# A change to a kernel

A Trainium2 kernel in raw Bass. Each change is traced through the code before it is run; then its result is given, and at the end why.

## The inputs

From the reference program:

~~~python
D_MODEL = 1024
BATCH = 1
SEQ = 256
DEPTH = 1
D_MIX = D_MODEL
D_POOL = D_MIX // 2
D_ATTN = D_MIX - D_POOL
POOL_WINDOWS = (2, 4, 8, 16)
N_POOL_GROUPS = len(POOL_WINDOWS)
POOL_GROUP_DIM = D_POOL // N_POOL_GROUPS
HEAD_DIM = 64
N_HEADS = D_ATTN // HEAD_DIM
DILATION_PAIRS = ((128, 1), (512, 4), (2048, 16))
Q_BLOCK = 128
D_PROJ_IN = D_POOL + 3 * D_ATTN
D_FF = 2816
N_MOD = 9
EPS = 1e-6
DEPTH_2 = 2
N_MIXERS = 2
N_HEADS_2 = D_MODEL // HEAD_DIM
MIX_WIDTH = N_HEADS_2 * HEAD_DIM
N_KV_A = max(1, N_HEADS_2 // 8)
N_KV_B = max(1, N_HEADS_2 // 4)
WINDOW = 128
MOBA_BLOCK = 256
MOBA_TOPK = 3
MOBA_Q_CHUNK = 16
ROPE_THETA = 10000.0
NORM_EPS = 1e-5
NEG = -1e30
N_LAYERS_A = (DEPTH_2 + 1) // 2
N_LAYERS_B = DEPTH_2 // 2
IN_A = 2 * MIX_WIDTH + 2 * N_KV_A * HEAD_DIM
IN_B = 2 * MIX_WIDTH + 2 * N_KV_B * HEAD_DIM
_drawn_inputs = setup_inputs
def setup_inputs(seed=0):
    out = dict(first_inputs(seed))
    for name, value in second_inputs(seed + 1).items():
        if name != "x":
            out[name + "_2"] = value
    return out
def setup_inputs(seed=0):
    import zlib
    import numpy as np
    out = dict(_drawn_inputs(seed))
    spreads = {}
    factors = {'b_ada': 2.69,
     'g_ffn1': 7.367,
     'g_mix': 4.872,
     'pool_scale': 5.284,
     'g_ffn2': 7.279,
     'norm_g_2': 8.0,
     'sinks_a_2': 5.317,
     'final_g_2': 2.943}
    for name, (base, spread) in spreads.items():
        noise = np.random.default_rng([zlib.crc32(name.encode()), seed]).standard_normal(out[name].shape)
        drawn = base * np.exp(spread * noise) if base else spread * noise
        out[name] = jnp.asarray(drawn.astype(out[name].dtype))
    for name, factor in factors.items():
        out[name] = (out[name] * factor).astype(out[name].dtype)
    return out
~~~

## The kernel

This version passes the check below. Parts that the changes do not touch are left out, as marked.

~~~python
from contextlib import ExitStack
import numpy as np
import concourse.bass as bass
from concourse import mybir
F32 = mybir.dt.float32
F32R = mybir.dt.float32r
ALU = mybir.AluOpType
ACT = mybir.ActivationFunctionType
AX_X = mybir.AxisListType.X
P = 128
S = 256
D = 1024
DC = D // P
F = 2816
UC = 256
UNIT = DC * UC
FB = F // UC
NS = 3
HD = 64
NEG = -1e30
EPS1, EPS2 = 1e-6, 1e-5
SCALE = HD ** -0.5
MOD_UNITS = 9 * D // UC
MOD_START = 2 * D // UC
SW = 384
C_IDENT, C_ROT, C_DIST, C_MULT, C_WIN, C_CAUSAL = 0, 128, 256, 640, 1024, 1408
C_COS, C_SIN, C_COUNT, C_END = 1792, 2048, 2304, 2368
def shape_constants():
    out = np.zeros((P, C_END), np.float32)
    out[:, C_IDENT:C_IDENT + P] = np.eye(P)
    for m in range(P):
        if m % HD < HD // 2:
            out[m + HD // 2, C_ROT + m] = -1.0
        else:
            out[m - HD // 2, C_ROT + m] = 1.0
    q = np.arange(P)[:, None]
    d = np.concatenate([q - np.arange(P)[None], P + q - np.arange(S)[None]], axis=1)
    out[:, C_DIST:C_DIST + SW] = np.maximum(d, 0)
    times = (d <= 128).astype(int) + (d % 4 == 0) + (d % 16 == 0)
    times = np.where(d >= 0, times, 0)
    out[:, C_MULT:C_MULT + SW] = np.where(times > 0, np.log(np.maximum(times, 1)), NEG)
    out[:, C_WIN:C_WIN + SW] = np.where((d >= 0) & (d < 128), 0.0, NEG)
    out[:, C_CAUSAL:C_CAUSAL + SW] = np.where(d >= 0, 0.0, NEG)
    inv = np.float32(10000.0) ** (-np.arange(0, HD, 2, dtype=np.float32) / np.float32(HD))
    ang = np.arange(S, dtype=np.float32)[None] * inv.astype(np.float32)[np.arange(P) % (HD // 2)][:, None]
    out[:, C_COS:C_COS + S] = np.cos(ang)
    out[:, C_SIN:C_SIN + S] = np.sin(ang)
    for g in range(4):
        w = 2 ** (g + 1)
        out[:, C_COUNT + 16 * g:C_COUNT + 16 * (g + 1)] = w / np.minimum(np.arange(16) + 1, w)
    return out
MIX_NORM = {"pool": 1, "window": 4, "causal": 5}
def mixer_plan():
    u, p, r, h, g, y, z = 3 * FB, 0, 0, 0, 0, 0, 0
    mods = MOD_START
    plans = {}
    for name in ("pool", "window", "causal"):
        steps = []
# ... lines 59 to 65 stand in the diff
            order += ["ROTK", "ROTQ", "Z0", "SC0"]
            for i in range(1, 4):
                order += [f"Q{i}", f"TPV{i - 1}", "ROTQ", f"Z{i}", f"SC{i}"]
            order += ["OUTA", "TPV3", "OUTB", "OUT1", "OUT2", "OUT3"]
        for what in order:
            kind, i = what.rstrip("0123456789"), what.lstrip("ABCDEFGHIJKLMNOPQRSTUVWXYZ")
            i = int(i) if i else 0
            st = dict(kind=kind, i=i, mixer=name)
            if kind in ("U", "K", "V", "KV", "Q", "Z", "W"):
                st.update(job=True, p=p, first=p == first_job)
                if kind == "Q":
                    q = p
                p += 1
                st["zs"] = z if kind == "Z" and i else 0
                z += kind == "Z"
                if kind == "W":
                    st["y"] = y
                    y += 1
                else:
                    st["u"] = u
                    u += 1
            elif kind in ("ROTK", "ROTQ"):
                st.update(r=r, p=p - 1 if kind == "ROTQ" else first_job)
                r += 1
            elif kind == "SC":
                st.update(h=h, local=h - first_head, rots=r, mods=mods, q=q)
                h += 4
            elif kind == "MOD":
                st["h"] = h
                mods = 22
            elif kind == "TPV":
                st.update(h=first_head + 4 * i, g=g, y=y, local=4 * i)
                g += 2
                y += 2
            elif kind in ("OUTA", "OUTB", "OUT"):
                st["u"] = u
                st["first_y"] = first_y
                if kind != "OUTA":
                    u += 1
            st["jobs"] = p
            st["zs_all"] = z
            steps.append(st)
        for st, after in zip(steps, steps[1:]):
            st["next"] = after
        if name == "pool":
            u += 3 * FB
        plans[name] = steps
    assert u == 3 * FB + 12 + 3 * FB + 13 + 14
    return plans, u
PLANS, UNITS = mixer_plan()
BY_ROWS = range(20, 32)
ADA_SLOT = {a: 1 if 9 <= a < 20 else a % 2 for a in range(MOD_START, MOD_UNITS)}
ADA_SLOT.update({a: (0, 2, 1)[(a - 20) % 3] for a in BY_ROWS})
def macc_slot(a):
    return a % 2 if a in BY_ROWS else ADA_SLOT[a]
def ada_landings(a):
    return 16 * sum(ADA_SLOT[n] == ADA_SLOT[a] for n in range(MOD_START, a + 1))
def products(a):
    return sum(n not in BY_ROWS for n in range(MOD_START, a + 1))
def slot_before(a):
    return max([n for n in range(MOD_START, a) if ADA_SLOT[n] == ADA_SLOT[a]], default=-1)
START_ORDER = (4, 0, 5, 1, 6, 2, 7, 3)
# ... lines 128 to 130 left out
def build(nc, x, c, w_ada, b_ada, g_ffn1, w1_gate, w1_up, w1_down, g_mix, w_in, w_pool, pool_scale, w_out,
          g_ffn2, w2_gate, w2_up, w2_down, g_final, norm_g_2, w_in_a_2, sinks_a_2, w_in_b_2, w_out_2,
          final_g_2, shape_consts, out):
    with ExitStack() as ctx:
# ... lines 135 to 138 left out
        raw = sb("raw", [P, NS, UNIT])
        whi = sb("whi", [P, NS, UNIT], F32R)
        wlo = sb("wlo", [P, NS, UNIT], F32R)
# ... lines 142 to 178 left out
        tiny = sb("tiny", [P, 4])
        junk = sb("junk", [P, 8])
# ... lines 181 to 215 left out
        landed = [sem(f"landed{s}") for s in range(NS)]
# ... lines 217 to 290 left out
        first_col = {"pool": dict(U=0, Q=512, K=1024, V=1536), "window": dict(Q=0, KV=1024, Z=1280),
                     "causal": dict(Q=0, K=1024, V=1280, Z=1536)}
# ... lines 293 to 295 left out
        def norm_shift(k, m):
            return mod[:, 24 * k + m:24 * k + m + 1] if k < 3 else tiny[:, 2:3]
# ... lines 298 to 302 left out
        def _(sp):
            def load_unit(u, view, add=0, reps=None):
                if u >= NS or reps is not None:
                    sp.wait_ge(lo_done, u - NS + 1 + (3 * reps if reps is not None else 0))
                sp.dma_start(raw[:, u % NS, :].rearrange("p (c n) -> p c n", c=view.shape[1]),
                             view).then_inc(landed[u % NS], 16)
            def load_ada(a, reps=None):
# ... lines 310 to 313 left out
                elif last >= 0:
                    sp.wait_ge(macc_done, last + 1 + (reps if reps is not None else 0))
                elif ADA_SLOT[a] == 2:
# ... lines 317 to 331 left out
            for f in range(2):
                base = FFN_UNIT[f]
                gate, up, down = ffn_w[f]
                if f == 1:
                    load_unit(base, gate[:, :, 0:UC])
# ... lines 337 to 340 left out
                if first:
                    sp.wait_ge(row_done, 6)
                    load_unit(2, gate[:, :, UC:2 * UC])
# ... lines 344 to 348 left out
                for start, end in ((1, 4), (4, FB - 1)) if first else ((0, 4), (4, FB - 1)):
                    with sp.Fori(start, end) as j:
                        u = base + 2
                        load_unit(u, gate[:, :, bass.ds(j * UC + UC, UC)], reps=j)
# ... lines 353 to 360 left out
                    elif end == 4:
# ... lines 362 to 368 left out
                for name in ("pool",) if first else ("window", "causal"):
                    for st in PLANS[name]:
                        if "u" not in st or st["kind"] == "OUTA":
                            continue
                        n = st["i"] if st["kind"] != "OUTB" else 0
                        if st["kind"] in ("OUTB", "OUT"):
# ... lines 375 to 390 left out
        def _(pool):
# ... lines 392 to 409 left out
            nc.gpsimd.memset(cpad[:, :, :], 0.0).then_inc(set_done, 1)
            pool.wait_ge(c_done, 1)
            product(8)
            product(9)
            with pool.Fori(0, FB - 1) as j:
                product(10, reps=j)
            def bias(h):
                if h >= 2:
                    pool.wait_ge(sm_read, h - 1)
                slope = 2.0 ** (-8.0 * (h + 1) / 8)
                link(nc.gpsimd.tensor_scalar(alibi[:, h % 2], consts[:, C_DIST:C_DIST + SW], -slope, None, ALU.mult))
                nc.gpsimd.tensor_tensor(alibi[:, h % 2], alibi[:, h % 2], consts[:, C_MULT:C_MULT + SW],
                                        ALU.add).then_inc(alibi_done, 1)
            def pooling(g):
                src = tmp[:, g]
                own = tmp[:, g, 8:8 + S]
                for i in range(g + 1):
                    to = pw[:, i % 2]
                    link(nc.gpsimd.tensor_tensor(to[:, 8:8 + S], src[:, 8:8 + S], src[:, 8 - 2 ** i:8 - 2 ** i + S],
                                                 ALU.add))
                    src = to
                win = src[:, 8:8 + S]
                link(nc.gpsimd.tensor_scalar(win, win, 1.0 / 2 ** (g + 1), None, ALU.mult))
                link(nc.gpsimd.tensor_tensor(win[:, 0:16], win[:, 0:16],
                                             consts[:, C_COUNT + 16 * g:C_COUNT + 16 * (g + 1)], ALU.mult))
                ins = nc.gpsimd.tensor_tensor(own, win, own, ALU.subtract)
                ins.then_inc(pooled, 1)
                pool.wait_ge(pooled, g + 1)
            add_squares(1)
            pool.wait_ge(tables_in, 16)
            bias(0)
            bias(1)
            pool.wait_ge(hlo_done, FB)
            link(nc.gpsimd.memset(tmp[:, :, 0:8], 0.0))
            for st in PLANS["pool"]:
                if st["kind"] == "U":
                    pool.wait_ge(job_out, st["p"] + 1)
                    pooling(2 * st["i"])
                    pooling(2 * st["i"] + 1)
                elif st["kind"] == "SC":
                    for h in range(max(2, 4 * st["i"]), 4 * st["i"] + 4):
                        bias(h)
            add_squares(2)
            for a in range(32, MOD_UNITS):
                product(a)
            for k in range(3, 6):
                add_squares(k)
        @block.scalar
        def _(act):
            def high(u, reps=None, by=None):
                if u >= UNITS:
                    return
                n = 16 * (u // NS + 1)
                act.wait_ge(landed[u % NS], n + 16 * reps if reps is not None else n)
                nc.scalar.activation(whi[:, u % NS], raw[:, u % NS], ACT.Copy).then_inc(hi_done, 1)
            def squares(k, chunks=range(DC)):
                for m in chunks:
                    act.wait_ge(res_done, DC * k + m + 1)
                    if m >= 4:
                        if k == 0:
                            act.wait_ge(ss_done, m - 3)
# ... lines 471 to 476 stand in the diff
                act.wait_ge(ss_done, DC + 5 * k)
                eps = tiny[:, 0:1] if k <= 3 else tiny[:, 1:2]
                nc.scalar.activation(std[:, :], ss_ps, ACT.Sqrt, bias=eps, scale=1.0 / D).then_inc(std_done, 1)
            def norm_high(k, chunks=range(DC)):
                for m in chunks:
                    act.wait_ge(t_done, DC * tnum[k] + m + 1)
                    nc.scalar.activation(nhi[:, m], tn[:, m % 4], ACT.Identity,
                                         bias=norm_shift(k, m)).then_inc(nhi_done, 1)
            def job(st):
                act.wait_ge(job_done, st["p"] + 1)
                bank = acc[st["p"] % 2]
                pair = bank[:, :].rearrange("p (b n) -> p b n", b=2)
                kind, i, mixer = st["kind"], st["i"], st["mixer"]
                if kind == "U":
                    ins = nc.scalar.activation(tmp[:, 2 * i:2 * i + 2, 8:8 + S], pair, ACT.Copy)
                elif kind == "K":
                    to = kd[:, 2 * i:2 * i + 2] if mixer == "pool" else kraw[:, :, :]
                    ins = nc.scalar.activation(to, pair, ACT.Copy)
                elif kind == "V":
                    ins = nc.scalar.activation(vv[:, :, UC * i:UC * (i + 1)], pair, ACT.Copy)
                elif kind == "KV":
                    nc.scalar.activation(kraw[:, 0], bank[:, 0:S], ACT.Copy)
                    ins = nc.scalar.activation(vv[:, :, 0:P], bank[:, S:2 * S].rearrange("p (b n) -> p b n", b=2),
                                               ACT.Copy)
                elif kind == "Q":
                    ins = nc.scalar.activation(qT[:, :, :] if mixer == "pool" else qraw[:, :, :], pair, ACT.Copy,
                                               scale=SCALE)
                elif kind == "Z":
                    if i:
                        act.wait_ge(og_done, z_pairs[mixer] + 2 * i)
                    ins = nc.scalar.activation(sz[:, :, :], pair, ACT.Tanh, scale=0.5)
                else:
                    if i:
                        act.wait_ge(ylo_done, st["y"])
                    for n in range(2):
# ... lines 512 to 518 stand in the diff
                    nc.scalar.activation(yhi[:, 2 * i:2 * i + 2], kraw[:, :, :], ACT.Copy).then_inc(yhi_done, 1)
                else:
                    high(st["u"] + NS)
            def duplicate(st):
                act.wait_ge(rope_done, st["r"] + 1)
                for half in range(2):
                    for src in range(2):
                        if st["mixer"] == "window":
                            to, of = kd[64 * half:64 * half + 64, src], kraw[64 * src:64 * src + 64, 0]
                        else:
                            to, of = kd[64 * half:64 * half + 64, src::2], kraw[64 * src:64 * src + 64, :]
                        ins = nc.scalar.activation(to, of, ACT.Copy)
                ins.then_inc(kd_done, 1)
            def softmax(st, heads=range(4)):
                for n in heads:
                    h = st["h"] + n
                    s = h % 4
                    act.wait_ge(nm_done, h + 1)
                    if st["mixer"] == "window":
                        head = st["local"] + n
                        nc.scalar.activation(esink[:, s], nm[:, s], ACT.Exp, bias=sinks[:, head:head + 1])
                    for b, (lo, up) in enumerate(((0, P), (P, SW))):
                        ins = nc.scalar.activation(prob[:, s, lo:up], prob[:, s, lo:up], ACT.Exp,
                                                   bias=nm[:, s, b:b + 1], accum_out=den[:, s, b:b + 1])
                    ins.then_inc(ex_done, 1)
            def probabilities(st, n):
                h = st["h"] + n
                act.wait_ge(tp_done, h + 1)
                nc.scalar.activation(probT[:, h % 2], tp[h % 2][:, 0:SW], ACT.Copy).then_inc(pt_done, 1)
            def outputs(st, early):
                if not early:
                    probabilities(st, 0)
                    probabilities(st, 1)
                probabilities(st, 2)
                probabilities(st, 3)
                for n in range(2):
                    g = st["g"] + n
                    act.wait_ge(og_done, g + 1)
                    nc.scalar.activation(yhi[:, y_chunk(st, n)], og[:, g % 2], ACT.Copy).then_inc(yhi_done, 1)
            def mixer(name):
                before = None
                for st in PLANS[name]:
                    if st["kind"] == "Q" and st["next"]["kind"] == "TPV":
                        probabilities(st["next"], 0)
# ... lines 563 to 589 stand in the diff
                            act.wait_ge(fin_mm, j + 1)
                        else:
                            k = MIX_NORM[name] + 1
                            act.wait_ge(delta, DC * RESIDUAL[k] + 2 * j + 2)
                            if j == 0:
                                load_sqrt(k)
                            squares(k, range(2 * j, 2 * j + 2))
                        if j < 3 or name == "causal":
                            high(st["u"] + NS)
                    before = st
            def ffn(f):
                base, n0 = FFN_UNIT[f], FB * f
                done = (FB * 3 - 1) * f
                def silu(i, reps=None):
                    add = reps if reps is not None else 0
                    if n0 + i > 0:
                        act.wait_ge(hid_done, n0 + i + add)
                    nc.scalar.activation(silu_g, sc[0][:, :].rearrange("p (b n) -> p b n", b=2),
                                         ACT.Silu).then_inc(silu_done, 1)
                def hidden_high(i, reps=None, buf=0):
                    act.wait_ge(hid_done, n0 + i + 1 + (reps if reps is not None else 0))
                    nc.scalar.activation(hid_hi[buf][:, :, :], hidden, ACT.Copy).then_inc(hhi_done, 1)
                act.wait_ge(ffn_used, done + 1)
                silu(0)
                high(base + 3)
                act.wait_ge(ffn_used, done + 2)
                high(base + 4)
                hidden_high(0)
                u = base + 2
                with act.Fori(0, FB - 2) as j:
                    act.wait_ge(ffn_used, 3 * j + (done + 3))
                    silu(1, reps=j)
                    high(u + 3, reps=j)
                    act.wait_ge(ffn_used, 3 * j + (done + 4))
                    high(u + 4, reps=j)
                    act.wait_ge(ffn_used, 3 * j + (done + 5))
                    hidden_high(1, reps=j)
                    high(u + 5, reps=j)
                n = FB - 2
                act.wait_ge(ffn_used, 3 * n + done + 3)
                silu(n + 1)
                high(u + 3 * n + 3)
                act.wait_ge(ffn_used, 3 * n + done + 4)
                hidden_high(n + 1, buf=1)
                high(u + 3 * n + 4)
                act.wait_ge(ffn_used, 3 * n + done + 5)
                high(u + 3 * n + 5)
                load_sqrt(FFN_NORM[f] + 1)
                squares(FFN_NORM[f] + 1)
            for at, g in ((8, g_mix), (16, g_ffn2), (32, norm_g_2), (48, pool_scale)):
                rows = g.rearrange("a (k p) -> (a k) p", p=P)
                act.dma_start(rowsB[at:at + rows.shape[0], :], rows).then_inc(rows_in, 16)
            act.dma_start(rowsB[24:32, :], g_final.rearrange("(k p) -> k p", p=P)).then_inc(rows_in, 16)
            act.wait_ge(gains_done, 2)
            act.wait_ge(set_done, 4)
            nc.scalar.activation(cpad[:, :, 0], gainT[:, 52:60], ACT.Silu).then_inc(c_done, 1)
            load_sqrt(0)
            squares(0)
            deviation(0)
            nc.scalar.activation(junk[:, 6:7], tiny[:, 0:1], ACT.Silu)
            norm_high(0, range(0, 6))
            high(0)
            norm_high(0, range(6, 8))
            high(1)
            high(2)
# ... lines 655 to 660 stand in the diff
            norm_high(2)
            high(FFN_UNIT[1] + 2)
            ffn(1)
            deviation(3)
            high(FFN_UNIT[1] + 3 * FB + 2)
# ... lines 666 to 675 stand in the diff
            for j in range(4):
                act.wait_ge(fin_mm, j + 1)
                for b in range(2):
                    ins = nc.scalar.activation((sq, tn)[j // 2][:, 2 * (j % 2) + b],
                                               out_acc["last"][j][:, b * S:(b + 1) * S], ACT.Square,
                                               accum_out=fss[:, b, j:j + 1])
                ins.then_inc(fss_done, 1)
            act.wait_ge(fsum_done, 1)
            nc.scalar.activation(fst[:, 1], fst[:, 0], ACT.Sqrt, bias=tiny[:, 1:2], scale=1.0 / D).then_inc(fstd_done, 1)
        @block.vector
        def _(dve):
            steps = [0]
            def link(ins):
                steps[0] += 1
                ins.then_inc(dve_step, 1)
                dve.wait_ge(dve_step, steps[0])
            def low(u, reps=None):
                if u >= UNITS:
                    return
                dve.wait_ge(hi_done, u + 1 + (3 * reps if reps is not None else 0))
                nc.vector.tensor_tensor(wlo[:, u % NS], raw[:, u % NS], whi[:, u % NS].bitcast(F32),
                                        ALU.subtract).then_inc(lo_done, 1)
            def residual(k, chunks=range(DC)):
                for m in chunks:
                    dve.wait_ge(delta, DC * RESIDUAL[k] + 2 * (m // 2) + 2)
                    bank = acc[m // 2] if k in (1, 3) else out_acc[RESIDUAL[k]][m // 2]
                    upd = bank[:, (m % 2) * S:(m % 2 + 1) * S]
                    if k == 5:
                        ins = nc.vector.tensor_tensor(hT[:, m], upd, hT[:, m], ALU.add)
                    else:
                        gate = mod[:, 40 + m:41 + m] if k == 2 else gate_h[:, k // 2, m:m + 1]
                        ins = nc.vector.scalar_tensor_tensor(out=hT[:, m], in0=upd, scalar=gate, in1=hT[:, m],
                                                             op0=ALU.mult, op1=ALU.add)
                    ins.then_inc(res_done, 1)
            def inverse_deviation(k):
                dve.wait_ge(std_done, k + 1)
                link(nc.vector.reciprocal(rstd[:, :], std[:, :]))
            def normalise(k):
                if k > 0:
                    inverse_deviation(k)
                for m in range(DC + 1):
                    if m < DC:
                        if k == 3:
                            nc.vector.scalar_tensor_tensor(out=hT[:, m], in0=hT[:, m], scalar=norm_gain(k, m),
                                                           in1=rstd[:, :], op0=ALU.mult,
                                                           op1=ALU.mult).then_inc(res_done, 1)
                            continue
                        if m >= 4:
                            dve.wait_ge(nlo_done, DC * tnum[k] + m - 3)
                        nc.vector.scalar_tensor_tensor(out=tn[:, m % 4], in0=hT[:, m], scalar=norm_gain(k, m),
                                                       in1=rstd[:, :], op0=ALU.mult, op1=ALU.mult).then_inc(t_done, 1)
                    if m > 0 and k != 3:
                        n = m - 1
                        dve.wait_ge(nhi_done, DC * tnum[k] + n + 1)
                        nc.vector.scalar_tensor_tensor(out=nlo[:, n], in0=tn[:, n % 4], scalar=norm_shift(k, n),
                                                       in1=nhi[:, n].bitcast(F32), op0=ALU.add,
                                                       op1=ALU.subtract).then_inc(nlo_done, 1)
            def reduce_products(a, reps=None):
                add = reps if reps is not None else 0
                dve.wait_ge(prod_done, products(a) + add)
                slot = macc_slot(a)
                last = max([n for n in range(a) if (n % 2 if n < MOD_START else macc_slot(n)) == slot], default=-1)
# ... lines 738 to 741 left out
            def mod_out(a, count=2, reps=None):
                n = 2 * count
                dve.wait_ge(mod_cols, a + count + (reps if reps is not None else 0))
                late = reps is None and 19 <= a
                ps = (mod3_ps if late and 22 <= a < 30 else mod2_ps if late and a != 32 else mod1_ps)[:, 0:n]
# ... lines 747 to 782 left out
            def job(st):
# ... lines 784 to 788 left out
                elif st["kind"] == "Q" and st["next"]["kind"] in ("TPV", "ROTK") or st["next"]["kind"] == "SC":
                    pass
                else:
                    low(st["u"] + NS)
# ... lines 793 to 809 left out
                nc.vector.tensor_tensor(to, a, b, ALU.add).then_inc(rope_done, 1)
            def masked_max(st, n):
                h = st["h"] + n
                s = h % 4
                dve.wait_ge(sc_done, h + 1)
                if st["mixer"] == "pool":
                    dve.wait_ge(alibi_done, h + 1)
                    mask = alibi[:, h % 2]
                else:
                    at = C_WIN if st["mixer"] == "window" else C_CAUSAL
                    mask = consts[:, at:at + SW]
                for b, (lo, up) in enumerate(((0, P), (P, SW))):
                    ins = nc.vector.tensor_tensor_reduce(out=prob[:, s, lo:up], in0=sc[h % 2][:, lo:up],
                                                         in1=mask[:, lo:up], scale=1.0, scalar=NEG,
                                                         op0=ALU.add, op1=ALU.max, accum_out=mx[:, s, b:b + 1])
                ins.then_inc(sm_read, 1)
                dve.wait_ge(sm_read, h + 1)
                if st["mixer"] == "window":
                    head = st["local"] + n
                    nc.vector.tensor_scalar(nm[:, s], mx[:, s], sinks[:, head:head + 1], -1.0, ALU.max,
                                            ALU.mult).then_inc(nm_done, 1)
                else:
                    nc.vector.tensor_scalar(nm[:, s], mx[:, s], -1.0, None, ALU.mult).then_inc(nm_done, 1)
            def divide(st, n):
                h = st["h"] + n
                s = h % 4
                dve.wait_ge(ex_done, h + 1)
                if st["mixer"] == "window":
                    link(nc.vector.tensor_tensor(den[:, s], den[:, s], esink[:, s], ALU.add))
                link(nc.vector.reciprocal(rden[:, s], den[:, s]))
                for b, (lo, up) in enumerate(((0, P), (P, SW))):
                    ins = nc.vector.tensor_scalar(prob[:, s, lo:up], prob[:, s, lo:up], rden[:, s, b:b + 1], None,
                                                  ALU.mult)
                ins.then_inc(p_done, 1)
            def outputs(st):
                for n in range(2):
                    g = st["g"] + n
                    dve.wait_ge(pv_done, g + 1)
                    dve.wait_ge(ylo_done, st["y"] + n - 1)
                    o = o_ps[n][:, 0:S]
                    if st["mixer"] == "pool":
                        ins = nc.vector.tensor_copy(og[:, g % 2], o)
                    else:
                        ins = nc.vector.scalar_tensor_tensor(out=og[:, g % 2], in0=o, scalar=0.5, in1=sz[:, n],
                                                             op0=ALU.mult, op1=ALU.mult)
                    ins.then_inc(og_done, 1)
                    ch = y_chunk(st, n)
                    dve.wait_ge(yhi_done, st["y"] + n + 1)
                    nc.vector.tensor_tensor(ylo[:, ch], og[:, g % 2], yhi[:, ch].bitcast(F32),
                                            ALU.subtract).then_inc(ylo_done, 1)
            def mixer(name):
                before, query = None, None
                for st in PLANS[name]:
                    kind = st["kind"]
                    if kind == "Q":
                        query = st
                    if st.get("job"):
                        job(st)
                    elif kind in ("ROTK", "ROTQ"):
                        rope(st)
                        if kind == "ROTQ":
                            low(query["u"] + NS)
# ... lines 872 to 881 stand in the diff
                            masked_max(st, 2)
                            divide(st, 1)
# ... lines 884 to 894 stand in the diff
                        if st["i"] < 3 or name == "causal":
                            low(st["u"] + NS)
                    elif kind == "ROW":
                        copy_late_row(st["i"])
                    elif kind == "MOD":
                        mod_out(st["i"])
                    before = st
            def gate(st):
                dve.wait_ge(job_out, st["p"] + 1)
                pair = acc[st["p"] % 2][:, :].rearrange("p (b n) -> p b n", b=2)
                nc.vector.scalar_tensor_tensor(out=sz[:, :, :], in0=sz[:, :, :], scalar=1.0, in1=pair, op0=ALU.add,
                                               op1=ALU.mult).then_inc(z_done, 1)
            def ffn(f):
                base, n0 = FFN_UNIT[f], FB * f
                done = (FB * 3 - 1) * f
                up_ps = sc[1][:, :].rearrange("p (b n) -> p b n", b=2)
                def hidden_product(i, reps=None):
                    add = reps if reps is not None else 0
                    dve.wait_ge(silu_done, n0 + i + 1 + add)
                    if n0 + i > 0:
                        dve.wait_ge(hlo_done, n0 + i + add)
                    nc.vector.tensor_tensor(hidden, silu_g, up_ps, ALU.mult).then_inc(hid_done, 1)
                def hidden_low(i, reps=None, buf=0):
                    dve.wait_ge(hhi_done, n0 + i + 1 + (reps if reps is not None else 0))
                    nc.vector.tensor_tensor(hid_lo[buf][:, :, :], hidden, hid_hi[buf][:, :, :].bitcast(F32),
                                            ALU.subtract).then_inc(hlo_done, 1)
                low(base + 3)
                dve.wait_ge(ffn_used, done + 2)
                hidden_product(0)
                low(base + 4)
                hidden_low(0)
                if f == 0:
                    reduce_products(8)
                    reduce_products(9)
                    mod_out(8, 1)
                for start, end in ((0, FB - 2),) if f == 0 else ((0, 2), (2, 6), (6, FB - 2)):
                    with dve.Fori(start, end) as j:
                        u = base + 2
                        low(u + 3, reps=j)
                        dve.wait_ge(ffn_used, 3 * j + (done + 4))
                        hidden_product(1, reps=j)
                        low(u + 4, reps=j)
                        hidden_low(1, reps=j)
                        low(u + 5, reps=j)
                        if f == 0:
                            mod_out(9, 1, reps=j)
                            reduce_products(10, reps=j)
                    if end == 2:
                        reduce_products(32)
                        reduce_products(33)
                    elif end == 6:
                        mod_out(32)
                        reduce_products(34)
                        reduce_products(35)
                n = FB - 2
                u = base + 2 + 3 * n
                low(u + 3)
                dve.wait_ge(ffn_used, 3 * n + done + 4)
                hidden_product(n + 1)
                hidden_low(n + 1, buf=1)
                low(u + 4)
                low(u + 5)
# ... lines 957 to 974 left out
            nc.vector.memset(tiny[:, 0:1], EPS1)
            nc.vector.memset(tiny[:, 1:2], EPS2)
            nc.vector.memset(tiny[:, 2:3], 0.0).then_inc(set_done, 1)
# ... lines 978 to 986 left out
            for i in range(4):
                if i:
                    copy_row(2 * i)
                if i == 3:
                    low(0)
# ... lines 992 to 994 left out
            low(1)
            low(2)
# ... lines 997 to 999 left out
            low(FFN_UNIT[0] + 3 * FB + 2)
# ... lines 1001 to 1005 left out
            low(FFN_UNIT[1] + 2)
            ffn(1)
            normalise(3)
            low(FFN_UNIT[1] + 3 * FB + 2)
# ... lines 1010 to 1013 left out
            low(PLANS["causal"][0]["u"] + 2)
# ... lines 1015 to 1026 left out
        def _(pe):
# ... lines 1028 to 1039 left out
            def sums_within(k, n):
                if n == 6:
                    sum_squares(k, None, True)
                elif n == 7:
# ... lines 1044 to 1103 left out
            def job(st):
# ... lines 1105 to 1121 left out
                if kind == "V" and st["next"]["kind"] == "SC":
                    scores(st["next"], (0, 1))
                if kind == "V":
                    ins = project_rows(bank, u % NS, 0, UC, 0)
                elif kind == "KV":
                    project(bank, u % NS, k, chunks=(0,))
                    ins = project_rows(bank, u % NS, P, P, S)
                elif kind == "Q" and st["next"]["kind"] == "TPV":
                    project(bank, u % NS, chunks=(0,))
# ... lines 1131 to 1133 left out
                    transposes(st["next"], 0)
                    transposes(st["next"], 1)
                    ins = project(bank, u % NS, chunks=(1,))
                elif kind == "Z":
                    project(bank, u % NS, chunks=(0,))
                    scores(st["next"], (0, 1))
                    ins = project(bank, u % NS, chunks=(1,))
                else:
                    ins = project(bank, u % NS, k)
# ... lines 1143 to 1193 left out
            def attend(st, early):
                if not early:
# ... lines 1196 to 1200 left out
                if st["next"]["kind"] == "ROTQ":
                    rotate(st["next"])
# ... lines 1203 to 1206 left out
            def out_product(st, j, m, chunks, first, last):
                hi, lo = rows8(whi, st["u"] % NS), rows8(wlo, st["u"] % NS)
# ... lines 1209 to 1216 left out
            def out_rows(st, j, b, chunks, last):
                hi, lo = rows8(whi, st["u"] % NS), rows8(wlo, st["u"] % NS)
# ... lines 1219 to 1234 left out
            def out_step(st, before):
# ... lines 1236 to 1238 left out
                early, late = range(0, 6), range(6, 8)
                if kind in ("OUTA", "OUT"):
                    pe.wait_ge(lo_done, st["u"] + 1)
                    pe.wait_ge(job_out, st["jobs"] - (kind == "OUTA"))
                    if kind == "OUT" and st["zs_all"]:
                        pe.wait_ge(z_done, st["zs_all"])
                if last_layer:
                    if kind == "OUTA":
                        residual_rows(0)
                        out_rows(st, 0, 0, early, False)
                        out_rows(st, 0, 1, early, False)
# ... lines 1250 to 1253 left out
                    if kind == "OUTB":
                        out_rows(st, 0, 0, late, True)
                        ins = out_rows(st, 0, 1, late, True)
# ... lines 1257 to 1263 left out
                if kind == "OUTA":
                    out_product(st, 0, 0, early, True, False)
                    if st["mixer"] == "pool":
                        scores(before, (2, 3))
                    out_product(st, 0, 1, early, False, False)
                    return
                if kind == "OUTB":
                    out_product(st, 0, 0, late, False, True).then_inc(delta, 1)
                    out_product(st, 0, 1, late, False, True).then_inc(delta, 1)
# ... lines 1273 to 1278 left out
            def mixer(name):
                before = None
                for st in PLANS[name]:
# ... lines 1282 to 1284 left out
                    elif kind in ("ROTK", "ROTQ"):
                        if before["kind"] != "TPV":
                            rotate(st)
                    elif kind == "SC":
                        if st["next"]["kind"] == "OUTA" and name == "pool":
                            scores(st, (0, 1))
                        else:
                            scores(st, (2, 3) if before["kind"] in ("Z", "V") else range(4))
                    elif kind == "TPV":
                        attend(st, before["kind"] == "Q")
                    elif kind in ("OUTA", "OUTB", "OUT"):
                        out_step(st, before)
                    elif kind == "ROW":
                        late_rows(st["i"])
                    elif kind == "MOD":
# ... lines 1300 to 1306 left out
                    before = st
            def ffn(f):
                base, n0, k = FFN_UNIT[f], FB * f, FFN_NORM[f]
                def gate(u, i, reps=None, norm=None):
                    add = reps if reps is not None else 0
                    pe.wait_ge(lo_done, u + 1 + 3 * add)
                    if n0 + i > 0:
                        pe.wait_ge(silu_done, n0 + i + add)
                    if norm == 0:
                        project(sc[0], u % NS, norm, over=range(0, 2))
                        pair_sums(3)
                    project(sc[0], u % NS, norm, over=range(2 if norm == 0 else 0, DC)).then_inc(ffn_used, 1)
                def up(u, i, reps=None):
# ... lines 1320 to 1323 left out
                    project(sc[1], u % NS).then_inc(ffn_used, 1)
                def down(u, i, reps=None, buf=0):
                    add = reps if reps is not None else 0
                    hi, lo = rows2(whi, u % NS), rows2(wlo, u % NS)
# ... lines 1328 to 1337 left out
                gate(base, 0, norm=k)
                up(base + 1, 0)
                gate(base + 2, 1)
# ... lines 1341 to 1349 left out
                for start, end in ((1, FB - 1),) if f == 0 else ((1, 3), (3, FB - 1)):
                    with pe.Fori(start, end) as j:
                        gate(base + 2, 1, reps=j)
# ... lines 1353 to 1415 left out
def heads_before_rotations():
    done = 0
    for name in ("pool", "window", "causal"):
        for st in PLANS[name]:
            if st["kind"] == "TPV":
                done = st["h"] + 4
            elif st["kind"] in ("ROTK", "ROTQ"):
# ... lines 1423 to 1442 left out
~~~

## The check

Each version is built for the chip and then run in the instruction-level simulator with its race detector on. The run must end, and the outputs must be finite and agree with the reference within bounds. A version can fail by a data race, a semaphore race, a deadlock, NaN or inf, wrong values, a read of memory that it has not written, or a refusal by the build. The simulator fills memory that was never written with NaN and refuses most reads of bytes that still belong to an earlier tile.

## Change 1, to the kernel above

~~~diff
--- before.py
+++ after.py
@@ -59,7 +59,7 @@
         first_job, first_head, first_pair, first_y, first_rot = p, h, g, y, r
         if name == "pool":
             order = ["U0", "ROW23", "U1", "MOD22", "ROW24", "K0", "ROW25", "K1", "MOD24", "ROW26", "V0", "ROW27", "Q0",
-                     "MOD26", "ROW28", "V1", "SC0", "W0", "W1", "Q1", "TPV0", "SC1", "OUTA", "TPV1", "OUTB", "ROW29",
+                     "MOD26", "ROW28", "W0", "W1", "V1", "SC0", "Q1", "TPV0", "SC1", "OUTA", "TPV1", "OUTB", "ROW29",
                      "OUT1", "MOD28", "ROW30", "OUT2", "ROW31", "OUT3", "MOD30"]
         else:
             order = ["KV0", "Q0"] if name == "window" else ["K0", "V0", "Q0"]
@@ -471,6 +471,8 @@
                         else:
                             act.wait_ge(sqs_done, 3 * (k - 1) + max(m - 4, 1))
                     nc.scalar.activation(sq[:, m % 4], hT[:, m], ACT.Square).then_inc(sq_done, 1)
+            def load_exp():
+                nc.scalar.activation(junk[:, 6:7], tiny[:, 0:1], ACT.Exp)
             def load_sqrt(n):
                 nc.scalar.activation(junk[:, n:n + 1], tiny[:, 0:1], ACT.Sqrt)
             def deviation(k):
@@ -512,7 +514,7 @@
                         ch = 48 + 2 * i + n
                         ins = nc.scalar.activation(kraw[:, n], pair[:, n], ACT.Copy, scale=gainT[:, ch:ch + 1])
                 ins.then_inc(job_out, 1)
-                if kind == "Z" or (kind == "Q" and st["next"]["kind"] == "TPV"):
+                if kind == "Z" or (kind == "Q" and st["next"]["kind"] == "TPV") or (kind == "V" and st["next"]["kind"] == "SC"):
                     return
                 if kind == "W":
                     act.wait_ge(job_out, st["p"] + 1)
@@ -563,27 +565,28 @@
                         probabilities(st["next"], 1)
                         if before["kind"] == "SC" and name != "pool":
                             high(before["after"] + NS)
-                    if st["kind"] == "Z":
+                    if st["kind"] == "Z" or st["kind"] == "V" and st["next"]["kind"] == "SC":
                         pass
                     elif st.get("job"):
                         job(st)
                     elif st["kind"] == "ROTK":
                         duplicate(st)
                     elif st["kind"] == "SC":
-                        if before["kind"] == "Z":
+                        if before["kind"] in ("Z", "V"):
                             softmax(st, (0, 1))
                             job(before)
                             softmax(st, (2, 3))
                             st["after"] = before["u"]
-                            if st["next"]["kind"] != "Q":
+                            if before["kind"] == "V" or st["next"]["kind"] != "Q":
                                 high(before["u"] + NS)
                         else:
                             softmax(st)
+                            high(st["late"] + NS)
                     elif st["kind"] == "TPV":
                         early = before["kind"] == "Q"
                         outputs(st, early)
                         if early:
-                            high(before["u"] + NS)
+                            st["next"]["late"] = before["u"]
                     elif st["kind"] in ("OUTB", "OUT"):
                         j = st["i"]
                         if name == "causal":
@@ -655,6 +658,7 @@
             ffn(0)
             deviation(1)
             norm_high(1)
+            load_exp()
             high(FFN_UNIT[0] + 3 * FB + 2)
             mixer("pool")
             deviation(2)
@@ -666,10 +670,12 @@
             squares(4)
             deviation(4)
             norm_high(4)
+            load_exp()
             act.wait_ge(late_in, 32)
             mixer("window")
             deviation(5)
             norm_high(5)
+            load_exp()
             high(PLANS["causal"][0]["u"] + 2)
             mixer("causal")
             load_sqrt(7)
@@ -872,10 +878,11 @@
                     elif kind == "SC":
                         masked_max(st, 0)
                         masked_max(st, 1)
-                        if before["kind"] == "Z":
+                        if before["kind"] in ("Z", "V"):
                             divide(st, 0)
                             divide(st, 1)
-                            gate(before)
+                            if before["kind"] == "Z":
+                                gate(before)
                             masked_max(st, 2)
                         else:
                             divide(st, 0)
@@ -884,11 +891,9 @@
                         masked_max(st, 3)
                         divide(st, 2)
                         divide(st, 3)
-                        low(before["u"] + NS) if before["kind"] in ("Z", "V") else None
+                        low((before if before["kind"] in ("Z", "V") else query)["u"] + NS)
                     elif kind == "TPV":
                         outputs(st)
-                        if name == "pool" and before["kind"] == "Q":
-                            low(before["u"] + NS)
                     elif kind in ("OUTB", "OUT"):
                         if name != "causal":
                             residual(MIX_NORM[name] + 1, range(2 * st["i"], 2 * st["i"] + 2))
~~~

### Trace

1. The hunks, in order.
- Plan: in the pool order, W0 and W1 move ahead of V1 and SC0. Touches job numbers p and the banks `acc[p % 2]`.
- `load_exp`: new ACT activation, reads `tiny[:, 0:1]`, writes `junk[:, 6:7]`.
- ACT `job`: V followed by SC returns early, before `high` (whi, hi_done).
- ACT `mixer`: V before SC is deferred into the SC step; `high` for such a V goes there; the `else` SC branch gains `high(st["late"] + NS)`; the TPV step's `high(before["u"] + NS)` becomes a store `st["next"]["late"]`.
- Three calls of `load_exp()`, before the three mixers.
- DVE `mixer`: SC after V gets the divide-early order, without `gate`.
- DVE `mixer`: `low` at every SC, with `query` when the step before is neither Z nor V; the pool-only `low` at TPV goes (wlo, lo_done).

2. Plan numbers. Pool starts at p=0 and u=3*11=33. Jobs now: U0 0, U1 1, K0 2, K1 3, V0 4, Q0 5, W0 6, W1 7, V1 8, Q1 9. Formerly V1 was 6, W0 7, W1 8. W takes no unit, so units stay: U0 33, U1 34, K0 35, K1 36, V0 37, Q0 38, V1 39, Q1 40, OUTA/OUTB 41, OUT1-3 42-44. The y numbers stay too: W0 0, W1 1, TPV0 2. Heads of SC0 are 0-3, of SC1 4-7.

3. Does the new job order break a bank or a count? Jobs are taken in p order on ACT: W0, W1, then V1 inside SC0, then Q1. `ins.then_inc(job_out, 1)` therefore still rises in p order. OUTA waits `job_out, st["jobs"] - (kind == "OUTA")` = 9, which now covers V1 in `acc[0]`, where it formerly covered W1 in the same bank. PE's bank-reuse wait lies in left-out lines, but the parity of successive jobs is unchanged. This closes as far as the printed lines reach.

4. Can SC0 in pool cycle? PE at V1 runs `scores(st["next"], (0, 1))`, then `project_rows`, then scores for heads 2 and 3. DVE runs `masked_max` 0 and 1, giving nm_done 1 and 2. ACT runs `softmax(st, (0, 1))`, giving ex_done 1 and 2, and DVE's `divide` 0 and 1 wait only for those. ACT then runs `job(before)`, waiting job_done 9, which PE's V1 product gives with no need of DVE's `divide`. DVE's `masked_max(st, 2)` waits sc_done 3 from PE. GpSimd's `bias(2)` waits sm_read 1. No cycle. ACT's W1 waits ylo_done 1, which DVE's W0 job supplies ahead of SC0; W needs the pooled data, and `pooling` waits only for the U jobs. Closed.

5. `high` and `low` in pool. SC0: before is V, so `high(before["u"] + NS)` = high(42); DVE's SC0 does low(42), waiting hi_done 43. Q1: `probabilities` 0 and 1, then `job`. The clause `name != "pool"` keeps high(42) from being done twice. TPV0: before is Q, so `st["next"]["late"] = 40`, and its next is SC1. SC1: before is TPV, so the else branch runs `softmax(st)` and high(43). DVE's SC1 ends with `query` = Q1, low(43), waiting hi_done 44. OUTA needs lo_done 42 and low(42) already gives 43, so PE can issue scores 2 and 3 within OUTA and feed SC1's softmax. TPV1 comes after OUTA, not early, so it stores nothing. Pool closes: each of units 42 and 43 is split once, in order.

6. `load_exp`. `tiny[:, 0:1]` is set by DVE's `memset(tiny[:, 0:1], EPS1)`, read by ACT after `act.wait_ge(set_done, 4)`. Column 6 of `junk` was already written by the Silu warm-up on ACT, and before each `load_exp` ACT waits in `norm_high` for `t_done`, which DVE raises behind its waits on `nhi_done` of ACT instructions issued after the last write of that column. The output is used by nothing printed. `Exp` with scalar defaults is legal. Closed.

7. The same ACT branch serves window and causal. Their order is `["ROTK", "ROTQ", "Z0", "SC0"]`, then for i=1..3 `[f"Q{i}", f"TPV{i - 1}", "ROTQ", f"Z{i}", f"SC{i}"]`. Where does `st["next"]["late"]` go here? The step after TPV0 is ROTQ, not SC. ACT's mixer has branches for jobs, ROTK, SC, TPV and OUTB/OUT; ROTQ matches none. SC1 has before = Z1, so the first branch is taken and `st["late"]` is not read. The old `high(before["u"] + NS)` for Q1 has no successor unless another line issues it.

8. Look for another issuer. Window units start at 78 (pool ends at 45, plus 33): KV0 78, Q0 79, Z0 80, Q1 81, Z1 82, Q2 83. The removed call was high(84). `job(Q1)` returns before `high` because its next is TPV. At Q1, `high(before["after"] + NS)` is Z0's: high(83). At SC1, whose next is Q2, `high` is skipped and Z1's high(85) waits for the Q2 step. No printed line issues high(84).

9. Count hi_done. `high(FFN_UNIT[1] + 3 * FB + 2)` is high(80), for hi_done 81. KV0's job gives high(81), 82. Q0 has next ROTK, so `job` gives high(82), 83. At Q1, high(83) gives 84. Are there surplus increments that could hide the gap? Pool issues one per unit as in step 5, and the FFN loops are untouched, so the total stays 84.

10. DVE at the same place. KV0: low(81). Q0: passed over in `job`, then low(82) at the first ROTQ. SC0: low(83), hi_done 84, met once ACT reaches Q1. Job Q1: pass, `query` = Q1. TPV0: `outputs`. ROTQ: `rope(st)`, then `low(query["u"] + NS)` = low(84), whose line is `dve.wait_ge(hi_done, u + 1 + ...)`, that is hi_done >= 85. Only 84 exist.

11. Can ACT advance to a later `high` and meet that count? After TPV0 it ignores ROTQ and passes Z1, then at SC1 runs `softmax(st, (0, 1))`. Window SC0 has h=8 and SC1 has h=12, so it waits `act.wait_ge(nm_done, h + 1)` = 13. nm_done comes only from DVE's `masked_max`; 8 pool heads and 4 window heads give 12. Head 12's `masked_max` stands behind low(84) on DVE. ACT waits for DVE and DVE for ACT. The next `high` on ACT lies beyond that softmax. Follow-up question: could a stale whi be read first? No, since low(84) never starts.

12. Remaining place: DVE's SC change in window. Before is Z, so `gate(before)` and `low(before["u"] + NS)` are as before. Causal has the same ROTQ gap but is never reached.

13. Ranking. Pool's reordering and its deferred high(43) hold together. The lost high(84) in the window mixer is certain on every schedule: DVE waits for hi_done 85 while ACT waits for nm_done 13. The wait blocks before any bad data is used, so the forecast is a deadlock in the window mixer, at the second ROTQ.

Verdict before the run: it deadlocks (chance of passing: 3 in 100).

### Result

The version deadlocked.

~~~text
DeadlockException: Deadlock detected!
simulate(): machine quiescent with 44 timeline(s) still parked — deadlock:
  core 0 I-2075: parked on SemWait { wait: SyncWait { sync_type: semaphore, id: 103, ant_name: Some("hi_done"), wait_mode: sem_ge_imm, wait_value: Some(85), wait_reg: None }, receive_overhead_ns: 7 }
  core 0 I-322: parked on SemWait { wait: SyncWait { sync_type: semaphore, id: 104, ant_name: Some("lo_done"), wait_mode: sem_ge_imm, wait_value: Some(85), wait_reg: None }, receive_overhead_ns: 0 }
  core 0 I-510: parked on SemWait { wait: SyncWait { sync_type: semaphore, id: 130, ant_name: Some("sq_done"), wait_mode: sem_ge_imm, wait_value: Some(42), wait_reg: None }, receive_overhead_ns: 35 }
[cut]
~~~

## Trying a fix

Steps 7 to 11 found it: I-2075's `hi_done` 85 is `low(84)` at the second window ROTQ. I-322's `lo_done` 85 follows. A repair must issue `high(before["u"] + NS)` at early TPV steps not followed by SC, in window and causal, keeping pool's deferral.

~~~diff
--- before.py
+++ after.py
@@ -586,6 +586,8 @@
                         early = before["kind"] == "Q"
                         outputs(st, early)
-                        if early:
+                        if early and st["next"]["kind"] == "SC":
                             st["next"]["late"] = before["u"]
+                        elif early:
+                            high(before["u"] + NS)
                     elif st["kind"] in ("OUTB", "OUT"):
                         j = st["i"]
~~~

Window and causal regain one `high` per early TPV, in unit order, so `hi_done` reaches 85 before ACT waits for head 12. Pool still defers unit 43 to SC1, the only SC that reads `late`. The remaining risks are a left-out wait tied to the old W and V job numbers, and the repeated write of `junk[:, 6:7]`. Neither outweighs the restored count, so a pass is expected. Chance of passing: 88 in 100.

The patched version passed the check.

The run confirms that every count in window and causal is now met and that pool's new order, the deferred unit 43 and `load_exp` pass with it; it was not run on a chip. The patch cures the fault by restoring the lost call. The early TPV step is not the only place for it: on ACT, `high(84)` could also stand at the ROTQ step, which still comes before the wait for `nm_done` 13. The patch gives up the deferral outside pool, where `late` had no reader. The same line mends causal, so no other place is left to mend. No hunk was tested alone.

## Why change 1 failed

The deciding rule comes from the code: a wait needs its count, so a call moved to a following step needs a reader in every plan that shares the handler. Before the change, the early TPV step made the call itself, whatever step came next. A chip would hang as well (not run): the Trainium skill's page on debugging hangs lists unsatisfiable semaphore waits as a usual cause.

The trace in hindsight. The forecast was right. Steps 7 to 11 decided it, and their numbers hold when recounted: pool units 33 to 44, window from 78, `high(80)` giving 81, then 82, 83 and 84. The failing run got as far as window, so pool's new order did not block it. Step 3 rested on left-out PE lines for the reuse of `acc`, and step 4 on left-out DVE lines for the `ylo_done` that W0's job supplies; the patched version keeps that job order and passes, which settles both for the simulator only. Step 12's causal gap was not reached in the failing run; the patched version's `elif early` covers it too. The trace named no other fault, and the passing run showed none.

To carry over. When a shared step handler stops issuing a call and leaves it to the following step, walk every plan that uses the handler and check that the following step really takes the branch that issues it. Then compare the other engine's next wait with the count.
